# A change to a kernel

A Trainium2 kernel in Tile. Each change is traced through the code before it is run; then its result is given, and at the end why.

## The inputs

From the reference program:

~~~python
D_MODEL = 1024
BATCH = 1
SEQ = 256
DEPTH = 2
HEAD_DIM = 64
GRID_W = 64
Q_BLOCK = 128
EPS = 1e-6
NEG_BIG = -1e30
F_MIN = 1e-6
A_HEADS = 6
A_KV_HEADS = 2
ROPE_THETA = 10000.0
B_HEADS = 4
B_KEY_DIM = 64
B_CHUNK = 64
C_HEADS = 6
C_KV_HEADS = 2
C_BRANCHES = ((128, 1), (512, 4), (2048, 16))
D_FF = 2816
CONV_W = 3
A_W = A_HEADS * HEAD_DIM
B_W = B_HEADS * HEAD_DIM
B_K = B_HEADS * B_KEY_DIM
C_W = C_HEADS * HEAD_DIM
MIX_W = A_W + B_W + C_W
SPLITS = (A_W, A_KV_HEADS * HEAD_DIM, A_KV_HEADS * HEAD_DIM,
          B_K, B_K, B_K, B_W, B_W,
          C_W, C_KV_HEADS * HEAD_DIM, C_KV_HEADS * HEAD_DIM)
IN_W = sum(SPLITS)
CONV_CH = 512
CONV_K = 3
FOX_HEADS = 8
FOX_WIDTH = FOX_HEADS * HEAD_DIM
EVEN_IN = 3 * CONV_CH + 3 * FOX_WIDTH + FOX_HEADS
NSA_GROUPS = 4
NSA_HPG = 4
NSA_HEADS = NSA_GROUPS * NSA_HPG
NSA_WIDTH = NSA_HEADS * HEAD_DIM
NSA_KV = NSA_GROUPS * HEAD_DIM
CMP_LEN = 32
CMP_STRIDE = 16
SLC_LEN = 64
SLC_TOPN = 16
WINDOW = 512
SLC_QCHUNK = 16
def setup_inputs(seed=0):
    out = dict(first_inputs(seed))
    for name, value in second_inputs(seed + 1).items():
        if name != "x":
            out[name + "_2"] = value
    return out
def setup_inputs(seed=0):
    import zlib
    import numpy as np
    out = dict(_drawn_inputs(seed))
    spreads = {}
    factors = {'norm_g': 4.089,
     'a_q_norm': 8.0,
     'a_k_norm': 8.0,
     'b_out_norm': 8.0,
     'c_q_norm': 8.0,
     'c_k_norm': 8.0,
     'conv_b': 5.767,
     'ada_b_2': 5.015,
     'norm_g_2': 2.739,
     'even_q_g_2': 56.248,
     'even_k_g_2': 56.525,
     'odd_b_gate_2': 64.0,
     'odd_q_g_2': 47.817,
     'odd_k_g_2': 43.206,
     'odd_cmp_pos_2': 50.295,
     'rel_table_2': 26.28,
     'even_b_f_2': 30.912,
     'odd_cmp_w1_2': 3.312,
     'odd_cmp_w2_2': 2.738,
     'peer_w_q_2': 3.102,
     'peer_keys_2': 3.149,
     'peer_u_2': 3.807,
     'peer_v_2': 3.122}
    for name, (base, spread) in spreads.items():
        noise = np.random.default_rng([zlib.crc32(name.encode()), seed]).standard_normal(out[name].shape)
        drawn = base * np.exp(spread * noise) if base else spread * noise
        out[name] = jnp.asarray(drawn.astype(out[name].dtype))
    for name, factor in factors.items():
        out[name] = (out[name] * factor).astype(out[name].dtype)
    return out
~~~

## The kernel

This version passes the check below. Parts that the changes do not touch are left out, as marked.

~~~python
from contextlib import ExitStack
from itertools import chain
import math
import numpy as np
import concourse.bass as bass
import concourse.tile as tile
from concourse import mybir
from concourse.masks import make_identity
F32 = mybir.dt.float32
F32R = mybir.dt.float32r
BF16 = mybir.dt.bfloat16
I32 = mybir.dt.int32
# ... lines 13 to 15 left out
OP = mybir.AluOpType
AX = mybir.AxisListType
PSUM = bass.MemoryType.PSUM
S = 256
D = 1024
NCH = 8
EPS = 1e-6
NEG = -1e30
# ... lines 24 to 82 left out
def _even_w_in(w):
    parts = [w[:, 1536:2048], w[:, 2048:2560]]
    for j in range(4):
        for o in (512, 1024, 0):
            parts.append(w[:, o + j * 128 : o + j * 128 + 128])
# ... lines 88 to 93 left out
def _odd_w_in(w):
    parts = [w[:, 1024:1280], w[:, 1280:1536], w[:, 1536:1792], w[:, 2048:2304]]
    for h in _NSA_HEADS:
        parts.append(_hd(w, 0, h))
# ... lines 98 to 105 left out
def _vectors(i):
    cols = []
    at = [0]
    def put(name, a):
        a = np.ascontiguousarray(a, dtype=np.float32)
        assert a.shape[0] == 128
        VEC[name] = (at[0], a.shape[1])
        at[0] += a.shape[1]
        cols.append(a)
    for l in range(2):
        put(f"ada_b{l}", _cols(i["b_ada"][l]))
        put(f"ng{l}0", _cols(i["norm_g"][l, 0]))
        put(f"ng{l}1", _cols(i["norm_g"][l, 1]))
# ... lines 119 to 123 left out
        put(f"lb{l}", np.concatenate([i["b_lb"][0, l].reshape(4, 64), i["b_lb"][1, l].reshape(4, 64)], axis=1).T)
# ... lines 125 to 127 left out
    VEC["split"] = (at[0], 0)
    for l in range(2):
        put(f"ada_b{2 + l}", _cols(i["ada_b_2"][l]))
        put(f"ng{2 + l}0", _cols(i["norm_g_2"][l, 0]))
        put(f"ng{2 + l}1", _cols(i["norm_g_2"][l, 1]))
        if l == 0:
            VEC["split"] = (VEC["split"][0], at[0])
# ... lines 135 to 146 left out
def _constants():
    c = {}
    sel = np.zeros((128, 12, 32), np.float32)
    for ch in range(12):
        sel[:64, ch, 2 * ch] = 1
        sel[64:, ch, 2 * ch + 1] = 1
    c["c_sel"] = sel.reshape(128, 384)
    c["c_selT"] = np.ascontiguousarray(sel.transpose(2, 1, 0)).reshape(32, 1536)
# ... lines 155 to 167 left out
    c["c_rope"] = np.concatenate([np.concatenate([cos, cos]), np.concatenate([sin, sin])], axis=1)
# ... lines 169 to 175 left out
    c["c_dil"] = np.concatenate(strips, axis=1)
    a = np.arange(128)
    masks = [(a[:, None] == a[None, :])]
    for lv in range(7):
        m = 1 << lv
        same = (a[:, None] // (2 * m)) == (a[None, :] // (2 * m))
        masks.append(same & ((a[:, None] // m) != (a[None, :] // m)))
    c["c_lev"] = np.concatenate(masks, axis=1).astype(np.float32)
# ... lines 184 to 203 left out
    c["c_iota"] = np.broadcast_to(np.arange(128, dtype=np.float32)[None, :], (128, 128)).copy()
    return c
def _arrays(i):
# ... lines 207 to 210 left out
    for l in range(2):
        a[f"ada{l}"] = _ada(i["w_ada"][l])
        a[f"win{l}"], a[f"wv{l}"] = _first_w_in(i["w_in"][l])
# ... lines 214 to 217 left out
        a[f"ada{2 + l}"] = _ada(i["ada_w_2"][l])
# ... lines 219 to 236 left out
    a.update(_constants())
    return {k: np.ascontiguousarray(v) for k, v in a.items()}
class Prog:
    def __init__(self, tc, A, out, first=0, last=8):
        self.tc, self.nc, self.A, self.out = tc, tc.nc, A, out
        self.first, self.last = first, last
        self.wn = 0
        self.ada = []
        self.due, self.pace = 0.0, 0.0
# ... lines 246 to 252 stand in the diff
            kw["space"] = space
        if side is not None:
            kw["side"] = side
        return self.tc.tile_pool(name=name, bufs=bufs, reuse_waits="tile", **kw)
    def vec(self, name, k=None):
        o, n = VEC[name]
        o -= self.vec0
        return self.vecs[:, o : o + n] if k is None else self.vecs[:, o + k : o + k + 1]
    def background(self, pace=None):
        self.due += self.pace if pace is None else pace
        while self.due >= 1.0 and self.ada:
            self.due -= 1.0
            self.ada_step()
# ... lines 266 to 274 left out
    def step(self):
        g = self.side[0]
        try:
            next(g)
        except StopIteration:
            self.side.pop(0)
    def drain(self, pace=0.0):
        while self.side:
            n = len(self.side)
            self.step()
# ... lines 285 to 299 stand in the diff
            out=raw, in0=raw, in1=self.csil[1], scale=1.0, scalar=0.0,
            op0=OP.mult, op1=OP.add, accum_out=self.mods[l][:, o : o + 1])
    def need(self, l, k):
        while self.ada and self.ada[0] < (l, 8 * k + 8):
            self.ada_step()
    def split(self, raw, shape, tag="w"):
        nc = self.nc
        hi = self.slot(shape, F32R, "whi", 1)
        lo = self.slot(shape, F32R, "wlo", 1)
        nc.scalar.copy(hi, raw)
        self.behind(nc.vector.tensor_sub(lo, raw, hi), self.hold)
        return hi, lo
# ... lines 312 to 323 left out
    def load(self, src, shape):
        raw = self.slot(shape, F32, "raw", 0)
        self.nc.sync.dma_start(raw, src)
        return raw
    def psum(self, es, mm, mi, att):
# ... lines 329 to 333 left out
        if att:
            self.at = es.enter_context(self.pool(name=f"at{self.pn}", bufs=att, space=PSUM))
    def bank(self):
        return self.mm.tile([128, 512], F32, name="mm", tag="mm")
    def short(self):
        return [self.mi.tile([128, 512], F32, name="mi", tag="mi") for _ in range(2)]
    def bank2(self):
        return self.bank().rearrange("p (a b)->p a b", a=2)
    def behind(self, ins, prev):
        if prev is not None:
            self.tc.add_manual_dep(ins.ins, prev.ins.name,
                                   mybir.DependencyInfo(mybir.DependencyClass.NoSync, mybir.DependencyReason.DATA),
                                   reason="order")
    def mm3(self, ps, w, x, start, stop):
        nc = self.nc
        (wh, wl), (xh, xl) = w, x
        a = nc.tensor.matmul(ps, wh, xh, start=start, stop=False)
        nc.tensor.matmul(ps, wh, xl, start=False, stop=False)
        return a, nc.tensor.matmul(ps, wl, xh, start=False, stop=stop)
    def gemm(self, w, blocks, x, consume, kc=8, early=None):
        blocks = list(blocks)
        if early is not None and self.pre is not None:
            n = EARLY[self.st]
            self.gemm_early(w, blocks[:n], consume, early)
            blocks = blocks[n:]
        for b in blocks:
            p = self.bank()[:, 0:S]
            self.gemm_block(p, w, b, x, kc)
            consume(b, p)
    def gemm_block(self, p, w, b, x, kc, first=True, last=True):
        k = 0
        while k < kc:
            kn = min(8, kc - k)
            raw = self.load(w[b][:, k * 128 : (k + kn) * 128].rearrange("p (k n)->p k n", n=128), [128, kn, 128])
            wh, wl = self.split(raw, [128, kn, 128])
            for q in range(kn):
                self.mm3(p, (wh[:, q, :], wl[:, q, :]), (x[0][:, k + q, :], x[1][:, k + q, :]),
                         first and k + q == 0, last and k + q == kc - 1)
            k += kn
            self.between()
    def gemm_early(self, w, blocks, consume, more):
        nc = self.nc
        more = list(more)
        xa, y, chunk = self.pre
# ... lines 378 to 385 stand in the diff
                    p = more.pop(0) if more and n + m >= 4 - len(more) else self.bank()
# ... lines 387 to 393 stand in the diff
            t = self.sq.tile([128, S + 2], F32, name="ev", tag="ev", bufs=2)
            nc.vector.tensor_mul(t[:, 0:S], p[:, 0:S], y)
            nc.scalar.copy(t[:, S : S + 2], p[:, S : S + 2])
            nc.scalar.activation(t[:, 0:S], t[:, 0:S], AF.Identity, bias=t[:, S : S + 1])
            consume(b, t[:, 0:S])
            while done < NCH * (n + 1) // len(blocks):
# ... lines 400 to 405 stand in the diff
        for i in range(4):
            raw = self.load(w[i].rearrange("p (k n)->p k n", n=512), [128, 2, 512])
            wh, wl = self.split(raw, [128, 2, 512])
            for q in range(2):
                k = 2 * i + q
                for tb in range(2):
                    t = slice(tb * 128, tb * 128 + 128)
                    self.mm3r(ps[tb], (hi[:, k, t], lo[:, k, t]), (wh[:, q, :], wl[:, q, :]), k == 0, k == 7)
            self.between()
        for tb in range(2):
            nc.scalar.copy(V[:, tb, :], ps[tb])
    def mm3r(self, ps, w, x, start, stop):
        self.mm3(ps, w, x, start, stop)
    def rsqrt(self, pool, src, P, N, inv_n, tag):
# ... lines 420 to 422 left out
        nc.scalar.activation(y, src, AF.Abs_reciprocal_sqrt, bias=self.eps[:P, 0:1], scale=inv_n)
        nc.vector.tensor_scalar(out=v, in0=src, scalar1=inv_n, scalar2=EPS, op0=OP.mult, op1=OP.add)
        nc.vector.scalar_tensor_tensor(out=u, in0=y, scalar=-0.5, in1=y, op0=OP.mult, op1=OP.mult)
        nc.vector.tensor_mul(u, u, v)
        self.scaled = nc.vector.scalar_tensor_tensor(out=y, in0=u, scalar=1.5, in1=y, op0=OP.add, op1=OP.mult)
        return y
    def open_scratch(self):
        self.ns = ExitStack()
        self.nn = getattr(self, "nn", 0) + 1
        self.sq = self.ns.enter_context(self.pool(name=f"np{self.nn}", bufs=1, side="right"))
        self.pairs[1] = tuple(self.sq.tile([128, NCH, S + 2], F32R, name=f"pair1{c}") for c in "hl")
    def close_scratch(self):
        self.ns.close()
    def open_x(self, es, src):
        self.xn = getattr(self, "xn", 0) + 1
        self.xp = es.enter_context(self.pool(name=f"x{self.xn}", bufs=1, side="right"))
        self.X = self.xp.tile([128, NCH, S], F32, name="X")
        self.nc.scalar.dma_start(self.X, src.rearrange("p (c t)->p c t", c=NCH))
    def mod_part(self, l, k):
        nc = self.nc
        self.need(l, k)
        t = self.cp.tile([128, 8], F32, name=f"mp{l}{k}")
        nc.vector.tensor_add(t, self.mods[l][:, 8 * k : 8 * k + 8], self.vec(f"ada_b{l}")[:, 8 * k : 8 * k + 8])
        if k in (1, 4):
            nc.vector.scalar_tensor_tensor(out=t, in0=t, scalar=1.0, in1=self.vec(f"ng{l}{k // 4}"),
                                           op0=OP.add, op1=OP.mult)
        return t
    def pair(self, n):
        hi, lo = self.pairs[n]
        return hi[:, :, 0:S], lo[:, :, 0:S]
    def prepare(self, l, which):
# ... lines 454 to 456 left out
        hi, lo = self.pairs[which]
        bb = b.unsqueeze(2).to_broadcast([128, 8, 2])
        nc.scalar.copy(hi[:, :, S : S + 2], bb)
        nc.vector.tensor_sub(lo[:, :, S : S + 2], bb, hi[:, :, S : S + 2])
        ps = self.ssp.tile([128, 512], F32, name="ss", tag="ss")
        self.ahead = (a, b, ps[:, 0:S], (hi, lo))
    def square(self, c):
        nc = self.nc
        sq = self.sq.tile([128, S], F32, name="sq", tag="sq", bufs=2)
        nc.scalar.activation(sq, self.X[:, c, :], AF.Square)
        nc.tensor.matmul(self.ahead[2], self.ones, sq, start=(c == 0), stop=(c == NCH - 1))
# ... lines 468 to 473 stand in the diff
        if first:
            a = self.mod_part(l, 1 + 3 * which)
            b = self.mod_part(l, 0 + 3 * which)
            ps = self.ssp.tile([128, 512], F32, name="ss", tag="ss")
            self.ahead = (a, b, ps[:, 0:S], None)
            for c in range(NCH):
                self.square(c)
        a, b, ss, xa = self.ahead
        self.ahead = None
        y = self.rsqrt(self.sq, ss, 128, S, 1.0 / D, "rs")
        hi, lo = self.h = self.pair(1 - which)
        def chunk(c):
            t = self.sq.tile([128, S], F32, name="sq", tag="sq", bufs=2)
            nc.vector.scalar_tensor_tensor(out=t, in0=self.X[:, c, :], scalar=a[:, c : c + 1], in1=y,
                                           op0=OP.mult, op1=OP.mult)
            nc.scalar.activation(hi[:, c, :], t, AF.Identity, bias=b[:, c : c + 1])
            nc.vector.scalar_tensor_tensor(out=lo[:, c, :], in0=t, scalar=b[:, c : c + 1],
                                           in1=hi[:, c, :], op0=OP.add, op1=OP.subtract)
        if first:
            for c in range(NCH):
                chunk(c)
        self.pre = None if first else (xa, y, chunk)
    def residual(self, gate, nxt=None):
        nc = self.nc
        if nxt is not None:
            self.prepare(*nxt)
        def consume(b, p):
# ... lines 501 to 517 stand in the diff
    def head_bc(self, rstd, nh, c):
        ps = self.mi.tile([128, 512], F32, name="mi", tag="mi")
        self.nc.tensor.matmul(ps[:, 0:S], self.selT[:nh, c, :], rstd, start=True, stop=True)
        return ps[:, 0:S]
    def probs_T(self, pool, P0, P1, causal):
        nc = self.nc
        pt = self.mi.tile([128, 2, S], F32, name="mi", tag="mi")
        T = pool.tile([128, 2, S], F32, name="PT", tag="PT", bufs=2)
        nc.tensor.transpose(pt[:, 0, 0:128], P0[:, 0:128], self.ident)
        nc.tensor.transpose(pt[:, 0, 128:256], P1[:, 0:128], self.ident)
        if not causal:
            nc.tensor.transpose(pt[:, 1, 0:128], P0[:, 128:256], self.ident)
        nc.tensor.transpose(pt[:, 1, 128:256], P1[:, 128:256], self.ident)
        if causal:
            nc.scalar.copy(T.rearrange("p a b->p (a b)")[:, 0:256], pt.rearrange("p a b->p (a b)")[:, 0:256])
            nc.scalar.copy(T[:, 1, 128:256], pt[:, 1, 128:256])
        else:
            nc.scalar.copy(T, pt)
        return T
    def split_o(self, p, hi, lo, c):
        nc = self.nc
        nc.scalar.copy(hi[:, c, :], p)
# ... lines 540 to 557 stand in the diff
            g = big.tile([128, 2, S], F32, name="g")
            qg = big.tile([128, 8, S], F32, name="qg")
            V = big.tile([128, 2, 512], F32, name="V")
            ss = {}
            cg = big.tile([128, 1], F32, name="cg")
            nc.vector.tensor_scalar(out=cg, in0=self.vec(f"cqg{l}"), scalar1=0.125, scalar2=None, op0=OP.mult)
            def consume(b, p):
                if b < 4:
                    nc.scalar.activation(f[:, b, :], p, AF.Sigmoid)
                elif b < 6:
                    for e in range(2):
                        h = 2 * (b - 4) + e
                        src = p[64 * e : 64 * e + 64, :]
                        nc.scalar.copy(q[0:64, h, :], src)
                        nc.vector.tensor_copy(q[64:128, h, :], src)
                elif b < 8:
                    ss["silu"] = nc.scalar.activation(g[:, b - 6, :], p, AF.Silu)
                else:
                    c = b - 8
                    s = (self.vec(f"aqg{l}") if c < 3 else self.vec(f"akg{l}") if c == 3 else
                         cg if c < 7 else self.vec(f"ckg{l}"))
                    sq = wk.tile([128, S], F32, name="hsq", tag="hsq")
                    nc.scalar.activation(sq, p, AF.Square)
                    nc.scalar.activation(qg[:, c, :], p, AF.Copy, scale=s)
                    if c % 4 == 0:
                        ss[c // 4] = self.head_ss(8)
                    nc.tensor.matmul(ss[c // 4], self.sel[:, c % 4, :], sq, start=(c % 4 == 0), stop=(c % 4 == 3))
            oh, ol = self.pair(0)
            def attend(mixer):
                q0 = 4 * mixer
                vo = 384 * mixer
                rstd = self.rsqrt(wk, ss[mixer], 8, S, 1.0 / 64, "Kt")
                swap = list(range(16, 32)) + list(range(16))
                for n in (3, 0, 1, 2):
                    c = q0 + n
                    bc = self.head_bc(rstd, 8, n)
                    if mixer == 0:
                        sh = wk.tile([128, S], F32, name="rsh", tag="rsh")
                        nc.vector.stream_shuffle(sh, qg[:, c, :], swap)
                        nc.gpsimd.tensor_mul(sh, sh, rope[:, 1, :])
                        nc.vector.tensor_mul(qg[:, c, :], qg[:, c, :], rope[:, 0, :])
# ... lines 599 to 602 left out
                for c in range(3):
                    o = self.at.tile([128, S], F32, name="o", tag="o")
                    for hf in range(2):
# ... lines 606 to 610 left out
                        sp = self.at.tile([128, 2, S], F32, name="s", tag="s", bufs=2)
                        Pm = wk.tile([128, 2, S], F32, name="P", tag="P")
                        st = wk.tile([128, 8], F32, name="st", tag="st")
                        for qb in range(2):
                            nc.tensor.matmul(sp[:, qb, :], qT[:, qb * 128 : qb * 128 + 128], kT, start=True, stop=True)
                        if mixer == 0:
                            nc.vector.tensor_reduce(out=st[:, 0:2], in_=sp, op=OP.max, axis=AX.X)
                            nc.vector.tensor_scalar(out=st[:, 2:4], in0=st[:, 0:2], scalar1=-0.125, scalar2=None, op0=OP.mult)
                            for qb in range(2):
                                nc.scalar.activation(Pm[:, qb, :], sp[:, qb, :], AF.Exp, bias=st[:, 2 + qb : 3 + qb],
                                                     scale=0.125, accum_out=st[:, 4 + qb : 5 + qb])
                        else:
                            for qb in range(2):
                                nc.vector.tensor_tensor_reduce(
                                    out=Pm[:, qb, :], in0=sp[:, qb, :], in1=dil[:, h, 128 - 128 * qb : 384 - 128 * qb],
                                    scale=1.0, scalar=NEG, op0=OP.add, op1=OP.max, accum_out=st[:, qb : qb + 1])
                            nc.vector.tensor_scalar(out=st[:, 2:4], in0=st[:, 0:2], scalar1=-1.0, scalar2=None, op0=OP.mult)
                            for qb in range(2):
                                nc.scalar.activation(Pm[:, qb, :], Pm[:, qb, :], AF.Exp, bias=st[:, 2 + qb : 3 + qb],
                                                     accum_out=st[:, 4 + qb : 5 + qb])
                        nc.vector.reciprocal(st[:, 6:8], st[:, 4:6])
                        for qb in range(2):
                            nc.vector.tensor_scalar(out=Pm[:, qb, :], in0=Pm[:, qb, :], scalar1=st[:, 6 + qb : 7 + qb],
                                                    scalar2=None, op0=OP.mult)
                        T = self.probs_T(wk, Pm[:, 0, :], Pm[:, 1, :], False)
                        for kb in range(2):
# ... lines 637 to 644 stand in the diff
            self.beside([self.hgrn(l, big, wk, f, q, g, V, lev, oh, ol, ss["silu"])], SPINS[l])
            self.gemm(w, range(12, 16), self.h, consume)
            self.drain(DRAIN[l])
            gate = self.mod_part(l, 2)
# ... lines 649 to 656 stand in the diff
        nc.vector.tensor_scalar(out=f, in0=f, scalar1=1e-6, scalar2=None, op0=OP.max)
        lo_, up = slice(0, 64), slice(64, 128)
        pre = big.tile([128, 4, S], F32, name="pre")
        suf = big.tile([128, 4, S], F32, name="suf")
        tots = [big.tile([128, 1024], F32, name="tot0"), big.tile([128, 512], F32, name="tot1")]
        kg = wk.tile([128, 4, S], F32, name="Kt", tag="Kt")
        flat = lambda a: a.rearrange("p h t->p (h t)")
        self.behind(nc.scalar.activation(tots[0], flat(f), AF.Ln), after)
        nc.vector.tensor_scalar(out=f, in0=f, scalar1=-1.0, scalar2=1.0, op0=OP.mult, op1=OP.add)
# ... lines 666 to 668 left out
        nc.scalar.copy(flat(pre)[lo_], tots[0][lo_])
        nc.scalar.copy(flat(suf)[up], tots[0][up])
        at = big.tile([128, 2, 4, S], F32, name="attn")
        nc.gpsimd.memset(at, 0.0)
# ... lines 673 to 675 left out
        def score(Kt, Qt, lv):
            for sb in range(2):
# ... lines 678 to 681 left out
                nc.vector.copy_predicated(at[:, sb, :, t], lev[:, lv : lv + 1, :].to_broadcast([128, 4, 128]), ps)
        score(f, q, 0)
        for lv in range(8):
# ... lines 685 to 687 left out
            half = lambda a, e: flat(a).rearrange("p (b two m)->p b two m", two=2, m=m)[:, :, e, :]
            tot = tots[lv % 2][:, 0 : 2 * nb].rearrange("p (b two)->p b two", two=2)
# ... lines 690 to 700 left out
            if lv < 7:
                nc.vector.tensor_add(half(pre, 1), half(pre, 1), tot[:, :, 0:1].to_broadcast([128, nb, m]))
                nc.vector.tensor_add(half(suf, 0), half(suf, 0), tot[:, :, 1:2].to_broadcast([128, nb, m]))
                nc.vector.tensor_add(tots[(lv + 1) % 2][:, 0:nb].unsqueeze(2), tot[:, :, 0:1], tot[:, :, 1:2])
                score(Kt, Qt, lv + 1)
            else:
                for sb, r in ((0, lo_), (1, up)):
# ... lines 708 to 712 left out
                    nc.scalar.copy(at[:, sb, :, tt], ps)
        yield
        ss = self.head_ss(8)
        oc = wk.tile([128, 2, S], F32, name="oc", tag="oc", bufs=1)
        for c in range(2):
            o = self.mi.tile([128, 512], F32, name="mi", tag="mi")[:, 0:S]
            for e in range(2):
                h = 2 * c + e
                for sb in range(2):
                    nc.tensor.matmul(o[64 * e : 64 * e + 64, :], V[:, sb, 128 + 64 * h : 192 + 64 * h], at[:, sb, h, :],
                                     start=(sb == 0), stop=(sb == 1))
            sq = wk.tile([128, S], F32, name="hsq", tag="hsq")
            nc.scalar.activation(sq, o, AF.Square)
            nc.tensor.matmul(ss, self.sel[:, c, :], sq, start=(c == 0), stop=(c == 1))
            nc.vector.scalar_tensor_tensor(out=oc[:, c, :], in0=o, scalar=self.vec(f"bog{l}"), in1=g[:, c, :],
                                           op0=OP.mult, op1=OP.mult)
        rstd = self.rsqrt(wk, ss, 8, S, 1.0 / 64, "Kt")
        for c in range(2):
            bc = self.head_bc(rstd, 8, c)
            nc.vector.tensor_mul(oc[:, c, :], oc[:, c, :], bc)
            nc.scalar.copy(oh[:, 6 + c, :], oc[:, c, :])
            nc.vector.tensor_sub(ol[:, 6 + c, :], oc[:, c, :], oh[:, 6 + c, :])
    def ffn(self, l):
        tc, nc, A = self.tc, self.nc, self.A
        self.norm(l, 1)
        with ExitStack() as es:
# ... lines 739 to 743 left out
            cw = [self.vec(f"cw{l}{k}") for k in range(3)]
            cb = self.vec(f"cb{l}")
# ... lines 746 to 749 left out
            def consume(b, p):
# ... lines 751 to 753 left out
                nc.scalar.activation(y, p, AF.Identity, scale=cw[1][:, k : k + 1], bias=cb[:, k : k + 1])
                nc.vector.scalar_tensor_tensor(out=y[:, 1:S], in0=p[:, 0 : S - 1], scalar=cw[0][:, k : k + 1],
                                               in1=y[:, 1:S], op0=OP.mult, op1=OP.add)
                nc.vector.scalar_tensor_tensor(out=y[:, 0 : S - 1], in0=p[:, 1:S], scalar=cw[2][:, k : k + 1],
                                               in1=y[:, 0 : S - 1], op0=OP.mult, op1=OP.add)
                ys[e] = y
                if e == 1:
# ... lines 761 to 769 left out
                    nc.scalar.copy(h, y)
# ... lines 771 to 773 left out
            def down(j):
                raw = self.load(A[f"wdr{l}"][j].rearrange("p (k n)->p k n", n=128), [128, 8, 128])
                w = self.split(raw, [128, 8, 128])
                prev = None
                for k in range(8):
                    a, _ = self.mm3(accs[k], (w[0][:, k, :], w[1][:, k, :]), rows[j], j == 0 and k % 2 == 0, False)
                    if j == 0:
                        self.behind(a, prev)
                        prev = a
                self.between()
            self.gemm(A[f"wup{l}"], range(2 * NFF), self.h, consume, early=[acc[3].rearrange("p a b->p (a b)")])
            gate = self.mod_part(l, 5)
            add = self.residual(gate, (l + 1, 0) if l + 1 < self.last / 2 else None)
            for b in range(8):
                self.gemm_block(accs[b], A[f"wdn{l}"], b, (ah, al), NFF - NROW, first=False, last=b % 2 == 1)
                if b % 2 == 1:
                    add(b - 1, accs[b - 1])
                    add(b, accs[b])
    def even(self):
        tc, nc, A = self.tc, self.nc, self.A
        l = 2
        self.norm(l, 0)
        with ExitStack() as es:
            big = es.enter_context(self.pool(name="ev", bufs=1))
            wk = es.enter_context(self.pool(name="evw", bufs=2))
            self.selectors(big, 8, 16)
# ... lines 800 to 807 left out
            nc.vector.tensor_scalar(out=qs, in0=self.vec("eqg"), scalar1=0.125, scalar2=None, op0=OP.mult)
            ss = self.head_ss(16)
            cu = {}
            def consume(b, p):
                if b < 8:
                    sq = wk.tile([128, S], F32, name="hsq", tag="hsq")
                    nc.scalar.activation(sq, p, AF.Square)
# ... lines 815 to 837 left out
            def attend():
# ... lines 839 to 842 left out
                for c in range(4):
                    o = self.at.tile([128, S], F32, name="o", tag="o")
                    for hf in range(2):
# ... lines 846 to 852 left out
                        st = wk.tile([128, 8], F32, name="st", tag="st")
# ... lines 854 to 888 left out
        nc, A = self.nc, self.A
# ... lines 890 to 895 left out
        ps = self.bank2()
# ... lines 897 to 904 left out
        nc.scalar.activation(e, a, AF.Exp, scale=-1.0)
        one = big.tile([8, S], F32, name="one")
        nc.vector.memset(one, 1.0)
        nc.scalar.activation(u, e, AF.Ln, bias=one[:, 0:1])
# ... lines 909 to 923 left out
    def odd(self):
        tc, nc, A = self.tc, self.nc, self.A
        l = 3
        self.norm(l, 0)
        with ExitStack() as es:
# ... lines 929 to 970 left out
            def consume(b, p):
# ... lines 972 to 980 left out
                sq = wk.tile([128, S], F32, name="hsq", tag="hsq")
# ... lines 982 to 988 left out
            ss = self.head_ss(24)
# ... lines 990 to 1045 left out
            def scale():
# ... lines 1047 to 1058 left out
            def weigh(h):
# ... lines 1060 to 1067 left out
                st = wk.tile([128, 3, 8], F32, name="st", tag="st")
                views = []
                sp = [self.at.tile([128, 2, S], F32, name="s", tag="s") for _ in range(2)]
                for qb in range(2):
# ... lines 1072 to 1078 left out
                    bias = strip[:, h4, S - n :]
# ... lines 1080 to 1125 left out
            def first():
# ... lines 1127 to 1146 left out
    def peer(self, i):
        tc, nc, A = self.tc, self.nc, self.A
        l = 2 + i
        self.norm(l, 1)
        with ExitStack() as es:
            tail = es.enter_context(self.pool(name=f"pt{i}", bufs=1)).tile([128, NE - NH, S], F32, name="tail")
            q = tail[:, 0:8, :]
            def consume(b, p):
# ... lines 1155 to 1189 left out
            def scatter(t0, a, b, n, prev):
                ps = self.mi.tile([128, 4, 128], F32, name="mi", tag="mi")
                for t in range(4):
                    m = nc.tensor.matmul(ps[:, t, :], a[:, t, :], b[t], start=True, stop=True)
                    self.behind(m, prev)
# ... lines 1195 to 1197 left out
                for hv, j0, j1 in pieces(n, NE):
                    nc.scalar.copy(hv[:, :, t0 : t0 + 4].rearrange("p j t->p t j"), ps[:, :, j0:j1])
# ... lines 1200 to 1202 left out
            for j in range(NE):
                if j % 2 == 0:
                    ps = self.bank2()
                raw = self.load(A[f"pu{i}"][j].rearrange("p (k n)->p k n", n=128), [128, 8, 128])
                w = self.split(raw, [128, 8, 128])
                for k in range(8):
                    a, z = self.mm3(ps[:, j % 2, :], (w[0][:, k, :], w[1][:, k, :]),
                                    (self.h[0][:, k, :], self.h[1][:, k, :]), k == 0, k == 7)
                    if k == 0 and j % 2 == 1:
                        self.behind(a, end)
                end = z
                while tasks and spent < n_top * (j + 1) / J_TOP:
                    cost, task = tasks.pop(0)
# ... lines 1216 to 1225 left out
                while built:
                    scatter(T, *built.pop(0), j + 1 if j % 2 == 1 else j, end)
                    T += 4
                while T + 4 * len(built) < min(ready, S * (j + 1 - J_W0) / (NE - 2.0 - J_W0)):
                    built.append(onehots(T + 4 * len(built)))
            while T < S:
                scatter(T, *(built.pop(0) if built else onehots(T)), NE, None)
                T += 4
            es2.close()
            with ExitStack() as es3:
# ... lines 1236 to 1239 left out
                acc = [self.bank2() for _ in range(4)]
                for j in range(NE):
                    raw = self.load(A[f"pv{i}"][j].rearrange("p (k n)->p k n", n=128), [128, 8, 128])
                    w = self.split(raw, [128, 8, 128])
                    ph = wk.tile([128, S], F32R, name="ph", tag="ph")
                    pl = wk.tile([128, S], F32R, name="pl", tag="pl")
                    nc.scalar.copy(ph, chunk(j)[:, 0, :])
                    nc.vector.tensor_sub(pl, chunk(j)[:, 0, :], ph)
                    prev = None
                    for k in range(8):
                        a, _ = self.mm3(acc[k // 2][:, k % 2, :], (w[0][:, k, :], w[1][:, k, :]), (ph, pl),
                                        j == 0 and k % 2 == 0, j == NE - 1 and k % 2 == 1)
                        if j == 0:
                            self.behind(a, prev)
# ... lines 1254 to 1256 left out
                self.sq = wk
                add = self.residual(gate, (3, 0) if i == 0 and self.last > 6 else None)
                for k in range(8):
                    add(k, acc[k // 2][:, k % 2, :])
    def topk_tasks(self, i, big, wk, q, keys, ijg):
# ... lines 1262 to 1272 left out
        def heads(tb, h):
            def f():
# ... lines 1275 to 1285 left out
                nc.vector.tensor_scalar(out=c2[:, 0:16], in0=sv[:, 1, h, :], scalar1=sv[:, 0, h, 0:1], scalar2=None, op0=OP.add)
                nc.vector.tensor_tensor(out=c2[:, 16:72].rearrange("p (a b)->p a b", b=8),
                                        in0=sv[:, 0, h, 1:8].unsqueeze(2).to_broadcast([128, 7, 8]),
                                        in1=sv[:, 1, h, 0:8].unsqueeze(1).to_broadcast([128, 7, 8]), op=OP.add)
                nc.vector.tensor_scalar(out=c2[:, 72:80], in0=sv[:, 0, h, 8:16], scalar1=sv[:, 1, h, 0:1], scalar2=None, op0=OP.add)
# ... lines 1291 to 1296 left out
        def index(tb):
            nc.vector.tensor_scalar(out=ab[:, 0], in0=ci, scalar1=3, scalar2=None, op0=OP.logical_shift_right)
            nc.vector.tensor_scalar(out=ab[:, 1], in0=ci, scalar1=7, scalar2=None, op0=OP.bitwise_and)
            row, col, end = abf[:, 0], abf[:, 1], cif
            nc.vector.scalar_tensor_tensor(out=end, in0=ci, scalar=72, in1=ab[:, 1], op0=OP.is_ge, op1=OP.mult)
            nc.vector.tensor_scalar(out=row, in0=ab[:, 0], scalar1=-1.0, scalar2=0.0, op0=OP.add, op1=OP.max)
            nc.vector.tensor_add(row, row, end)
            nc.vector.tensor_scalar(out=col, in0=ab[:, 0], scalar1=1, scalar2=8.0, op0=OP.is_equal, op1=OP.mult)
            nc.vector.tensor_add(col, col, ab[:, 1])
            nc.vector.tensor_sub(col, col, end)
            nc.vector.tensor_copy(sif, si)
        def lookup(p, hh):
            io = self.iotab[:, 0:16]
            eq = wk.tile([128, 2, 16, 16], BF16, name="eq", tag="cand", bufs=1)
            for e in range(2):
                h = 2 * hh + e
                nc.vector.tensor_tensor(out=eq[:, e], in0=abf[:, p, h, :].unsqueeze(2).to_broadcast([128, 16, 16]),
                                        in1=io.unsqueeze(1).to_broadcast([128, 16, 16]), op=OP.is_equal)
                nc.vector.tensor_tensor(out=eq[:, e], in0=eq[:, e],
                                        in1=sif[:, p, h, :].unsqueeze(1).to_broadcast([128, 16, 16]), op=OP.mult)
            nc.vector.tensor_reduce(out=res[:, p, 32 * hh : 32 * hh + 32].rearrange("p (a b)->p a b", a=2),
                                    in_=eq, op=OP.add, axis=AX.X)
        def finish(tb):
            g = res[:, 2, :].rearrange("p (h k)->p h k", h=8)
            nc.vector.tensor_tensor(out=g, in0=cv, in1=cv[:, :, 0:1].to_broadcast([128, 8, 16]), op=OP.subtract)
            nc.scalar.activation(g, g, AF.Exp)
            nc.vector.tensor_reduce(out=sm[:, 0, :], in_=g, op=OP.add, axis=AX.X)
            nc.vector.reciprocal(sm[:, 1, :], sm[:, 0, :])
            nc.vector.tensor_tensor(out=g, in0=g, in1=sm[:, 1, :].unsqueeze(2).to_broadcast([128, 8, 16]), op=OP.mult)
# ... lines 1326 to 1328 left out
            for k in range(3):
                nc.scalar.activation(ijg[:, k, tb * 128 : tb * 128 + 128], ps[:, 128 * k : 128 * k + 128], AF.Copy,
                                     scale=-1.0 if k == 0 else 1.0)
        out = []
        for tb in range(2):
            out += [(3.2, heads(tb, h)) for h in range(8)]
            out.append((1.5, lambda tb=tb: index(tb)))
            out += [(2.0, lambda p=p, hh=hh: lookup(p, hh)) for p in range(2) for hh in range(4)]
            out.append((0.8, lambda tb=tb: finish(tb)))
        return out
    def load_vectors(self, pool, k):
        nc = self.nc
        s0, s1 = VEC["split"]
        self.vec0 = s0 if k else 0
        n = self.nv - s0 if k else s1
        self.vecs = pool.tile([128, n], F32, name=f"vecs{k}")
        nc.scalar.dma_start(self.vecs, self.A["vecs"][:, self.vec0 : self.vec0 + n])
    def lower_bounds(self, pool):
# ... lines 1347 to 1353 stand in the diff
        nc.scalar.activation(lbt[:, 2:4, :], lbt[:, 2:4, :], AF.Exp)
        nc.vector.tensor_add(lbt[:, 4, :], lbt[:, 2, :], lbt[:, 3, :])
# ... lines 1356 to 1362 stand in the diff
            self.cp = es.enter_context(self.pool(name="const", bufs=1))
            self.wp = es.enter_context(self.pool(name="wts", bufs=1))
            self.ssp = es.enter_context(self.pool(name="ss", bufs=1, space=PSUM))
            cp = self.cp
            self.nv = A["vecs"].shape[1]
            self.pairs = {0: tuple(cp.tile([128, NCH, S + 2], F32R, name=f"pair0{c}") for c in "hl")}
            self.ident = cp.tile([128, 128], F32, name="ident")
            self.ones = cp.tile([128, 128], F32, name="ones")
            self.eps = cp.tile([128, 1], F32, name="eps")
            self.iotab = cp.tile([128, 128], BF16, name="iotab")
            self.mods = {}
            self.csil = None, None
            self.park = [nc.dram_tensor(f"park{i}", (128, NCH * S), F32, kind="Internal").ap() for i in range(2)]
            self.scratch = nc.dram_tensor("scratch", (16, 384), F32, kind="Internal").ap()
# ... lines 1377 to 1386 stand in the diff
            self.ada = [(l, o) for l in layers for o in range(48)]
            self.xs, vs = ExitStack(), None
            for st in range(self.first, self.last):
                if vs is None or st == 4:
                    if vs is not None:
                        vs.close()
# ... lines 1393 to 1403 stand in the diff
                        self.psum(ws, *BANKS[st])
                    self.pace = PACE[st]
                    self.st = st
                    stages[st]()
                if st == 5 and self.last > 6:
                    self.open_scratch()
            nc.sync.dma_start(self.out.rearrange("p (c t)->p c t", c=NCH), self.X)
            if self.last not in (6, 8):
                self.close_scratch()
            self.xs.close()
            vs.close()
def kernel(**inputs):
# ... lines 1416 to 1419 left out
    A = {}
    feed = {}
    for name, a in arrays.items():
        n = f"in_{name}"
        A[name] = nc.dram_tensor(n, a.shape, mybir.dt.from_np(a.dtype), kind="ExternalInput").ap()
        feed[n] = a
    out = nc.dram_tensor("out_T", (128, NCH * S), F32, kind="ExternalOutput").ap()
# ... lines 1427 to 1431 left out
~~~

## The check

Each version is built for the chip and then run in the instruction-level simulator with its race detector on. The run must end, and the outputs must be finite and agree with the reference within bounds. A version can fail by a data race, a semaphore race, a deadlock, NaN or inf, wrong values, a read of memory that it has not written, or a refusal by the build. The simulator fills memory that was never written with NaN and refuses most reads of bytes that still belong to an earlier tile. Tile gives a tile its slot at its first write; tiles of one tag take their slots in the order in which the code first writes them, while other ready work may be reordered; a deadlock over slots is found when the kernel is built.

## Change 1, to the kernel above

~~~diff
--- before.py
+++ after.py
@@ -246,7 +246,8 @@
         self.side, self.turn, self.spin = [], 0.0, 0.0
         self.pre = None
         self.ahead = None
-        self.hold = self.scaled = None
+        self.hold = self.scaled = self.late = None
+        self.begun = []
     def pool(self, name, bufs, space=None, side=None):
         kw = {}
         if space is not None:
@@ -285,15 +286,15 @@
             self.background(pace)
             if len(self.side) == n:
                 self.side.append(self.side.pop(0))
-    def ada_step(self):
-        nc = self.nc
-        l, o = self.ada.pop(0)
+    def ada_step(self, at=0):
+        nc = self.nc
+        l, o = self.ada.pop(at)
         if self.csil[0] != (l // 2, self.xn):
             t = self.xp.tile([128, 1024], F32, name="csil", tag="csil", bufs=1)
             nc.sync.dma_start(t, self.A[f"c{l // 2 + 1}"].to_broadcast([128, 1024]))
             nc.scalar.activation(t, t, AF.Silu)
             self.csil = (l // 2, self.xn), t
-        if o == 0:
+        if l not in self.mods:
             self.mods[l] = self.cp.tile([128, 48], F32, name=f"mod{l}")
         raw = self.load(self.A[f"ada{l}"][o], [128, 1024])
         nc.vector.tensor_tensor_reduce(
@@ -378,8 +379,8 @@
         done = 0
         for n, b in enumerate(blocks):
             if n % 2 == 0:
-                two = []
-                for m, e in enumerate(blocks[n : n + 2]):
+                two = self.begun[n : n + 2]
+                for m, e in enumerate(blocks[n : n + 2] if not two else ()):
                     raw = self.load(w[e].rearrange("p (k n)->p k n", n=128), [128, 8, 128])
                     if n + m == 3:
                         self.hold = self.scaled
@@ -387,7 +388,7 @@
                     two.append((p, *self.split(raw, [128, 8, 128])))
                     self.between()
                 for ks in (range(7), range(7, 8)):
-                    for p, wh, wl in two:
+                    for p, wh, wl in two if n >= len(self.begun) else ():
                         for k in ks:
                             self.mm3(p[:, 0 : S + 2], (wh[:, k, :], wl[:, k, :]), (xa[0][:, k, :], xa[1][:, k, :]), k == 0, k == 7)
             p = two[n % 2][0]
@@ -400,6 +401,7 @@
                 chunk(done)
                 done += 1
         self.hold = None
+        self.begun = []
     def gemm_v(self, w, hi, lo, V):
         nc = self.nc
         ps = [self.bank() for _ in range(2)]
@@ -468,6 +470,32 @@
         if c == 3:
             one = self.sq.tile([128, 1], F32, name="one", tag="one")
             nc.scalar.activation(one, sq[:, 0:1], AF.Abs_reciprocal_sqrt, bias=self.eps)
+    def begin(self, l, w, blocks, banks):
+        nc = self.nc
+        mod = self.cp.tile([128, 2, NCH], F32, name="shsc")
+        b, a = mod[:, 0, :], mod[:, 1, :]
+        hi, lo = self.pairs[0]
+        ps = self.ssp.tile([128, 512], F32, name="ss", tag="ss")
+        self.ahead = (a, b, ps[:, 0:S], (hi, lo))
+        self.begun = []
+        for e, p in zip(blocks, banks):
+            raw = self.load(w[e].rearrange("p (k n)->p k n", n=128), [128, 8, 128])
+            self.begun.append((p, *self.split(raw, [128, 8, 128])))
+        bias = self.vec(f"ada_b{l}")
+        for c in range(NCH):
+            for o in (8 + c, c):
+                self.ada_step(self.ada.index((l, o)))
+            m = self.mods[l]
+            nc.vector.tensor_add(mod[:, :, c : c + 1], m[:, 0 : 16].rearrange("p (a k)->p a k", a=2)[:, :, c : c + 1],
+                                 bias[:, 0:16].rearrange("p (a k)->p a k", a=2)[:, :, c : c + 1])
+            nc.vector.scalar_tensor_tensor(out=a[:, c : c + 1], in0=a[:, c : c + 1], scalar=1.0,
+                                           in1=self.vec(f"ng{l}0", c), op0=OP.add, op1=OP.mult)
+            bb = b[:, c : c + 1].to_broadcast([128, 2])
+            nc.scalar.copy(hi[:, c, S : S + 2], bb)
+            nc.vector.tensor_sub(lo[:, c, S : S + 2], bb, hi[:, c, S : S + 2])
+            self.scaled_chunk(c)
+            for p, wh, wl in self.begun:
+                self.mm3(p[:, 0 : S + 2], (wh[:, c, :], wl[:, c, :]), (hi[:, c, :], lo[:, c, :]), c == 0, c == 7)
     def norm(self, l, which):
         nc = self.nc
         first = self.ahead is None
@@ -501,17 +529,22 @@
             x = self.X[:, b, :]
             nc.vector.scalar_tensor_tensor(out=x, in0=p, scalar=gate[:, b : b + 1], in1=x, op0=OP.mult, op1=OP.add)
             if nxt is not None:
-                a, _, _, (hi, lo) = self.ahead
-                nc.scalar.activation(hi[:, b, 0:S], x, AF.Copy, scale=a[:, b : b + 1])
-                nc.vector.scalar_tensor_tensor(out=lo[:, b, 0:S], in0=x, scalar=a[:, b : b + 1], in1=hi[:, b, 0:S],
-                                               op0=OP.mult, op1=OP.subtract)
-                self.square(b)
+                self.scaled_chunk(b)
         return consume
+    def scaled_chunk(self, c):
+        nc = self.nc
+        x = self.X[:, c, :]
+        a, _, _, (hi, lo) = self.ahead
+        self.late = nc.scalar.activation(hi[:, c, 0:S], x, AF.Copy, scale=a[:, c : c + 1])
+        nc.vector.scalar_tensor_tensor(out=lo[:, c, 0:S], in0=x, scalar=a[:, c : c + 1], in1=hi[:, c, 0:S],
+                                       op0=OP.mult, op1=OP.subtract)
+        self.square(c)
     def selectors(self, pool, n, nh):
         self.sel = pool.tile([128, n, nh], F32, name="sel")
         self.selT = pool.tile([nh, n, 128], F32, name="selT")
-        self.nc.scalar.dma_start(self.sel, self.A["c_sel"].rearrange("p (a b)->p a b", b=32)[:, 0:n, 0:nh])
+        first = self.nc.scalar.dma_start(self.sel, self.A["c_sel"].rearrange("p (a b)->p a b", b=32)[:, 0:n, 0:nh])
         self.nc.scalar.dma_start(self.selT, self.A["c_selT"].rearrange("p (a b)->p a b", b=128)[0:nh, 0:n, :])
+        return first
     def head_ss(self, nh):
         ps = self.ssp.tile([128, 512], F32, name="ss", tag="ss")
         return ps[:nh, 0:S]
@@ -540,18 +573,23 @@
         nc.vector.tensor_sub(lo[:, c, :], p, hi[:, c, :])
     def mixers(self, l):
         tc, nc, A = self.tc, self.nc, self.A
+        w = A[f"win{l}"]
+        early = self.short()
+        if self.ahead is None:
+            self.begin(l, w, range(4), [self.bank(), self.bank(), *early])
         self.norm(l, 0)
         with ExitStack() as es:
             big = es.enter_context(self.pool(name=f"mix{l}", bufs=1))
             wk = es.enter_context(self.pool(name=f"mwk{l}", bufs=2))
-            self.selectors(big, 4, 8)
+            late = self.late
+            self.behind(self.selectors(big, 4, 8), late)
             rope = big.tile([128, 2, S], F32, name="rope")
             dil = big.tile([128, 6, 384], F32, name="dil")
             lev = big.tile([128, 8, 128], U8, name="lev")
-            nc.scalar.dma_start(rope, A["c_rope"].rearrange("p (a b)->p a b", a=2))
-            nc.scalar.dma_start(dil, A["c_dil"].rearrange("p (a b)->p a b", a=6))
+            self.behind(nc.scalar.dma_start(rope, A["c_rope"].rearrange("p (a b)->p a b", a=2)), late)
+            self.behind(nc.scalar.dma_start(dil, A["c_dil"].rearrange("p (a b)->p a b", a=6)), late)
             levf = wk.tile([128, 8, 128], F32, name="Kt", tag="Kt")
-            nc.scalar.dma_start(levf, A["c_lev"].rearrange("p (a b)->p a b", a=8))
+            self.behind(nc.scalar.dma_start(levf, A["c_lev"].rearrange("p (a b)->p a b", a=8)), late)
             nc.gpsimd.tensor_copy(lev, levf)
             f = big.tile([128, 4, S], F32, name="f")
             q = big.tile([128, 4, S], F32, name="q")
@@ -637,8 +675,7 @@
                             nc.tensor.matmul(o[off : off + 64, :], V[:, kb, vo + off : vo + off + 64], T[:, kb, :],
                                              start=(kb == 0), stop=(kb == 1))
                     self.split_o(o, oh, ol, 3 * mixer + c)
-            w = A[f"win{l}"]
-            self.gemm(w, [0, 1, 2, 3, 6, 7, 8, 9, 10, 11], self.h, consume, early=self.short())
+            self.gemm(w, [0, 1, 2, 3, 6, 7, 8, 9, 10, 11], self.h, consume, early=early)
             self.gemm_v(A[f"wv{l}"], *self.h, V)
             self.beside([chain(attend(0), attend(1))], SPINS[l])
             self.gemm(w, [4, 5], self.h, consume)
@@ -649,8 +686,8 @@
             self.gemm(A[f"wout{l}"], range(8), (oh, ol), self.residual(gate, (l, 1) if self.last > 2 * l + 1 else None))
     def hgrn(self, l, big, wk, f, q, g, V, lev, oh, ol, after):
         nc = self.nc
-        lb, oml = self.lower[l]
         if l > 0:
+            lb, oml = self.lower_bounds(big)
             for h in range(4):
                 nc.vector.tensor_scalar(out=f[:, h, :], in0=f[:, h, :], scalar1=oml[:, h : h + 1],
                                         scalar2=lb[:, h : h + 1], op0=OP.mult, op1=OP.add)
@@ -1347,7 +1384,6 @@
         nc = self.nc
         lbt = pool.tile([128, 6, 4], F32, name="lbt")
         b0, b1 = self.vec("lb0"), self.vec("lb1")
-        nc.vector.memset(lbt[:, 0, :], 0.0)
         nc.vector.tensor_tensor(out=lbt[:, 1, :], in0=b0, in1=b1, op=OP.max)
         nc.vector.tensor_sub(lbt[:, 2, :], b0, lbt[:, 1, :])
         nc.vector.tensor_sub(lbt[:, 3, :], b1, lbt[:, 1, :])
@@ -1356,7 +1392,7 @@
         nc.vector.reciprocal(lbt[:, 4, :], lbt[:, 4, :])
         nc.vector.tensor_mul(lbt[:, 5, :], lbt[:, 3, :], lbt[:, 4, :])
         nc.vector.tensor_scalar(out=lbt[:, 4, :], in0=lbt[:, 5, :], scalar1=-1.0, scalar2=1.0, op0=OP.mult, op1=OP.add)
-        self.lower = [(lbt[:, 0, :], None), (lbt[:, 5, :], lbt[:, 4, :])]
+        return lbt[:, 5, :], lbt[:, 4, :]
     def build(self):
         tc, nc, A = self.tc, self.nc, self.A
         with ExitStack() as es:
@@ -1377,10 +1413,6 @@
             make_identity(nc, self.ident)
             nc.gpsimd.memset(self.ones, 1.0)
             nc.gpsimd.memset(self.eps, EPS)
-            with self.pool(name="io", bufs=1) as io:
-                t = io.tile([128, 128], F32, name="iota")
-                nc.scalar.dma_start(t, A["c_iota"])
-                nc.vector.tensor_copy(self.iotab, t)
             stages = [lambda: self.mixers(0), lambda: self.ffn(0), lambda: self.mixers(1), lambda: self.ffn(1),
                       self.even, lambda: self.peer(0), self.odd, lambda: self.peer(1)]
             layers = range(self.first // 2, (self.last + 1) // 2)
@@ -1393,11 +1425,13 @@
                     vs = ExitStack()
                     vp = vs.enter_context(self.pool(name=f"vec{st // 4}", bufs=1))
                     self.load_vectors(vp, st // 4)
-                    if st < 4:
-                        self.lower_bounds(vp)
                 if st == self.first:
                     self.open_x(self.xs, A["xT"])
                     self.open_scratch()
+                    iota = self.sq.tile([128, 128], F32, name="iota")
+                    nc.gpsimd.iota(iota, pattern=[[1, 128]], base=0, channel_multiplier=0,
+                                   allow_small_or_imprecise_dtypes=True)
+                    nc.gpsimd.tensor_copy(self.iotab, iota)
                 with ExitStack() as ws:
                     self.weights(ws, WMORE[st])
                     if st != 6:
~~~

### Trace

1. The hunks in order.
- `__init__`: adds `self.late` and `self.begun`.
- `ada_step(at=0)`: pops any entry; `mods[l]` is created on the first use of `l`.
- `gemm_early`: takes preloaded entries from `self.begun`, skips their load and matmuls, and clears the list at the end.
- `begin`: new; tile `shsc` in `cp`, one `ss` bank, four weight splits, 16 ada steps, and per-chunk scaling, squaring and matmuls.
- `residual`: body moved to `scaled_chunk`, which sets `self.late`.
- `selectors`: returns its first DMA.
- `mixers`: `short()` and `begin` come before `norm`; constant DMAs are placed behind `late`.
- `hgrn`/`lower_bounds`: computed in `big` for `l > 0`; row 0 memset dropped.
- `build`: the iota DMA becomes a GpSimd iota in `self.sq`; `lower_bounds` removed from the vector load.

2. `begin` runs when `self.ahead is None`, at stage 0 (`first=0`). Later mixers have `ahead` set by `residual(gate, (l + 1, 0) ...)` in `ffn`. For `mixers(1)`, `ahead` comes from `ffn(0)`, so `begin` is skipped and `self.begun` is [].

3. Weight slots: is it possible to hold four splits at once? `begin` loops over 4 blocks, each calling `self.load` and `self.split`, so 4 `whi` and 4 `wlo` are live until the last chunk, c = 7. Between them 16 `ada_step` calls each take a `raw` slot of [128,1024] fp32. In the old `gemm_early`, pairs are held: two at a time. The number of slots comes from `slot` and `self.weights(ws, WMORE[st])`, whose lines are left out. The `raw` slots are freed after split, since `nc.scalar.copy(hi, raw)` and the subtraction depend only on DMA. If `whi` has fewer than 4 slots, the fourth split's write waits for the release of the first, which needs `mm3` at c = 7; the build would find a deadlock if that `mm3` in turn depended on the fourth split. The printed lines do not state the count. `slot(shape, dtype, tag, 1)` takes an index into a tuple, apparently per-stage counts; `WMORE[st]` suggests extra. This stays open. The diff shows no change to WMORE or to `slot`.

4. Does the old code hint at the count? `EARLY[self.st]` blocks, and `more.pop(0) if more and n + m >= 4 - len(more)`: with two `more` banks the blocks 2 and 3 use them. `if n + m == 3: self.hold = self.scaled` makes the fourth block's `lo` subtraction come behind the scaling of rsqrt. With the hold, the fourth weight is loaded while the first ones are still held, as the chunk-7 matmuls of all blocks wait for the residual. That prefetch suggests four slots but does not fix them.

5. `gemm_early` with `begun` of length 4. At n = 0, `two = begun[0:2]`, and `blocks[...] if not two else ()` gives no load. `n >= len(self.begun)` is 0 >= 4, false: no matmul. At n = 1, `p = two[1][0]`. At n = 2, `begun[2:4]`. If `EARLY[0]` is 4, the loop ends there. If EARLY[0] were 6, n = 4 would get [] and load, with `more` still holding two banks: `more.pop(0)` would reuse banks already consumed. With EARLY[0] = 2, blocks 2 and 3 would be recomputed by the plain gemm. Either is arithmetic-consistent. Blocks are [0,1,2,3,...] and `range(4)` matches.

6. PSUM: banks are `[self.bank(), self.bank(), *early]`. `early = self.short()` allocates two `mi` tiles at `tile()`, but they get slots at first write, in block order: mm, mm, mi, mi. In `mixers(1)`, `short()` has moved before `norm`; nothing in `norm` or `selectors` uses `mi`, and the earliest `mi` write remains the early gemm. In `mixers(0)` the earliest `mi` write is `begin`'s `mm3` at c = 0. Four groups accumulate interleaved across c, each in its own bank: `first_mm` clears only its 2 KiB bank, as the Trainium skill's PSUM page says, and width S+2 = 258 fp32 fits 512. The `ss` group sits in its own bank. No mixing.

7. `norm` after `begin`: `first = self.ahead is None` is False, so `a, b, ss, xa = self.ahead` and `self.h = self.pair(1 - which)` = pair 1. `begin` writes pairs[0], which=0. `prepare` for `which` uses `self.pairs[which]`, the same. pairs[1] comes from `open_scratch`, called in `build` before. `self.pre = (xa, y, chunk)`, so early gemm fires, and chunks write h before the remaining blocks: `while done < NCH * (n + 1) // len(blocks)` runs all 8.

8. Values in `begin`. `a = mod[:,1]`, `b = mod[:,0]`. Mods columns 0..7 are shift and 8..15 scale (`mod_part(l, 1)` is scale). `m[:, 0:16]` viewed a=2: index 0 column c, index 1 column 8+c; matching `ada_b` 0:16. Then a = (a + 1)·ng. Matches `mod_part` for k = 1 with `ng{l}0`. `p = xa·W` with xa = a·x, then columns S carry b·W; `t = p*y + p[S]`. Correct. `t[:, S : S + 1]` uses hi/lo of b. In mm3, columns 256..257 of both hi and lo are written for chunk c before its matmul. In `square(c)`, `c == 0` starts and c = 7 stops.

9. Does tile dependency break on `mods[0]` being written out of order? First step (0, 8) gives `l not in self.mods`, creates it; columns 8 then 0 then 9... each written by `accum_out` before the add reads column c and 8+c. `self.ada.index((0, 8+c))`: the list starts with all 48 for layer 0; any removal before? `background` calls occur in `between()`, whose body is left out; `begin` does not call `between`. `load` does not call it. So all 16 are present. Later `need(0, 2)`: `self.ada[0] < (0, 24)` pops what is left of 16..23; fine, since 0..15 are removed.

10. `csil`: `self.csil[0] != (l // 2, self.xn)`; first call allocates in `self.xp`, existing since `open_x` precedes. Fine, as before. `self.hold` is None, so the splits in `begin` have no dependency.

11. `norm` leaves `self.scaled` as before; `self.hold = self.scaled` is set only inside the skipped loop, then cleared. `late` is the chunk-7 Copy activation on ScalarE. Could a constant DMA behind it cycle? For `mixers(1)`, `late` is the last scaled chunk from `ffn(0)`, earlier in order. The DMAs are issued on nc.scalar, the same engine as `late`: a NoSync edge. No cycle. `levf` tag `Kt` is unchanged.

12. `lower_bounds(big)` in `hgrn` at l = 1: `self.vec("lb0")` reads `self.vecs` of part 0, since stage 2 < 4. Rows 1..5 are written before reading; row 0 is never read. The Exp on scalar adds table loads only. The returns are lb = row 5, oml = row 4, as before. `big` stays open while `hgrn` runs as a side generator until `drain`; `drain` precedes the close. Its `tile` is allocated amid the `with`. Size is 6·4·4 = 96 bytes. At l = 0 nothing used `lb`.

13. iota: `nc.gpsimd.iota` into fp32 with pattern [[1,128]], multiplier 0, gives 0..127 per partition, equal to `c_iota`. GpSimd writes SBUF, legal; copy to bf16 exact to 128. The copy follows on GpSimd, with the semaphore from Tile. The source in `self.sq` grows it by 512 bytes for the first scratch; when `io` was scoped before, it freed. `self.first` is 0 here. `c_iota` remains an unused input; `A` still declares it.

14. Space growth: `shsc` 64 bytes, `lbt` moved to `big`, iota 512 bytes. Small; the total cannot be formed.

15. The wait cycle over `raw`: 4 weight loads then 16 ada loads rotate through `raw`; ada's `tensor_tensor_reduce` frees each in order and depends only on `csil`. In the code it follows the splits. No cycle if the splits have slots.

16. Weighing. The only open risk is the four simultaneous `whi`/`wlo` slots of step 3; everything printed closes. The riskiest new access is the interleaved four-bank accumulation, closed by `[self.bank(), self.bank(), *early]` being four separate tiles and `c == 0, c == 7`. The forecast is a pass, with a slot deadlock at build as the alternative.

Verdict before the run: it passes the check (chance of passing: 73 in 100).

### Result

The version passed the check.

## Why change 1 passed

A near version deadlocked:

~~~text
DeadlockException: Deadlock detected!
Tile mod0_110 (needed by I-146, InstTensorTensor from kernel.py::489) is waiting for a slot of tag 'mod0' (without tag= or offset=, a tile's tag is its name) of pool 'const' (bufs=1); all of that tag's slots are held by mod0_139.
Tile whi_444 (needed by I-446, InstTensorCopy from kernel.py::310) is waiting for a slot of tag 'whi' (without tag= or offset=, a tile's tag is its name) of pool 'wts' (bufs=3); all of that tag's slots are held by whi_114, whi_120, whi_126.
[cut]
~~~

From that version to this one:

~~~diff
--- before.py
+++ after.py
@@ -473,5 +473,5 @@
     def begin(self, l, w, blocks, banks):
         nc = self.nc
-        mod = self.cp.tile([128, 2, NCH], F32, name="mod0")
+        mod = self.cp.tile([128, 2, NCH], F32, name="shsc")
         b, a = mod[:, 0, :], mod[:, 1, :]
         hi, lo = self.pairs[0]
~~~

The easiest break is the name of `begin`'s new tile. `begin` allocates `mod` in `self.cp`, the pool "const" with `bufs=1`, and `ada_step` allocates `self.mods[l]` there as `f"mod{l}"`. An untagged tile's tag is its name, as the message states, so equal names would share one slot.

The near version called the tile "mod0", which is also the name of `mods[0]`. Creation order does not help, since a slot is taken at first write: `ada_step` wrote first, and mod0_139, likely `mods[0]`, held the slot. I-146, an InstTensorTensor, likely the `tensor_add` into `mod`, needed the slot for mod0_110. That add also reads `mods[0]`, so the slot could not be free before it.

With no scale and shift, the chunk matmuls could never be scheduled. The splits in `begun` stayed live, likely whi_114, whi_120 and whi_126, which held every `whi` slot of "wts" against whi_444. That second line follows from the first.

`name="shsc"` matches no other name printed for `self.cp`, so the two tiles have a slot each. The rule comes from the message. The build of this version also shows that four splits held through 16 `ada_step` calls get slots; `slot` is left out, so where the fourth sits is not printed.

On a chip. No chip run of this version is shown, and a pass in the simulator leaves that open.

The trace in hindsight. The trace never compared `name="shsc"` with `name=f"mod{l}"`, so it passed over the deciding line; step 14 gives only that tile's 64 bytes. Steps 5 to 9, on begun blocks, banks, values and ada order, carried the forecast.

Step 3 is false in "`nc.scalar.copy(hi, raw)` and the subtraction depend only on DMA": the subtraction also reads `hi`, and both writes need `whi` and `wlo` slots. Step 15 is false in saying that ada's `tensor_tensor_reduce` "depends only on `csil`": it also reads its own `raw` load, and its `accum_out` writes `mods[l]`, which needs a slot. Step 16's "The only open risk" leaves out the shared tag.

Steps 3 to 5 rest on the left-out `slot`, `WMORE` and `EARLY`. The result settles the slot doubt of step 3: no deadlock over four held splits. The near message gives "wts" three `whi` slots.

To carry over. When a change adds an untagged tile to a `bufs=1` pool, compare its name with every other name in that pool, f-string names expanded: two tiles that one instruction needs at once must not share a tag that has only one slot.
